# A change to a kernel

A Trainium2 kernel in raw Bass. Each change is traced through the code before it is run; then its result is given, and at the end why.

## The inputs

From the reference program:

~~~python
D_MODEL = 1024
BATCH = 1
SEQ = 128
DEPTH = 2
DEC_BATCH = 1
DEC_SEQ = 1024
PAST_LEN = 128
GRID_W = 64
HEAD_DIM = 64
H_ATTN = 6
KV_ATTN = 2
H_MLSTM = 4
H_NBHD = 6
D_FF = 4 * D_MODEL
Q_BLOCK = 128
MLSTM_CHUNK = 64
NA_ROWS = 8
NA_COLS = 16
ROPE_THETA = 10000.0
EPS = 1e-6
N_MOD = 6
W_ATTN = H_ATTN * HEAD_DIM
W_KV = KV_ATTN * HEAD_DIM
W_MLSTM = H_MLSTM * HEAD_DIM
W_NBHD = H_NBHD * HEAD_DIM
MIX_WIDTH = W_ATTN + W_MLSTM + W_NBHD
N_GATES = 4 * H_MLSTM
IN_SPLITS = (W_ATTN, W_KV, W_KV, W_MLSTM, W_MLSTM, W_MLSTM, W_MLSTM, N_GATES, W_NBHD, W_NBHD, W_NBHD)
IN_WIDTH = sum(IN_SPLITS)
kernel_name = "hybrid_diffusion_gqa_mlstm_natten_step"
~~~

The reference program's inputs, by name, type and shape:

~~~text
x_prompt: float32 [1, 128, 1024]
x_sample: float32 [1, 1024, 1024]
c: float32 [1, 1024]
cache_k_attn: float32 [1, 2, 128, 2, 64]
cache_v_attn: float32 [1, 2, 128, 2, 64]
cache_k_nbhd: float32 [1, 2, 128, 6, 64]
cache_v_nbhd: float32 [1, 2, 128, 6, 64]
state_mlstm_C: float32 [1, 2, 2, 4, 64, 64]
state_mlstm_n: float32 [1, 2, 2, 4, 64]
state_mlstm_m: float32 [1, 2, 2, 4]
c_ctx: float32 [1024]
w_ada: float32 [2, 1024, 6144]
b_ada: float32 [2, 6144]
g_pre_mix: float32 [2, 1024]
g_post_mix: float32 [2, 1024]
g_pre_ffn: float32 [2, 1024]
g_post_ffn: float32 [2, 1024]
w_in: float32 [2, 1024, 2832]
q_norm_attn: float32 [2, 64]
k_norm_attn: float32 [2, 64]
mlstm_gate_bias: float32 [2, 16]
mlstm_out_norm: float32 [2, 4, 64]
nbhd_rel_bias: float32 [2, 6, 15, 31]
w_out: float32 [2, 1024, 1024]
w_ffn_up: float32 [2, 1024, 4096]
w_ffn_down: float32 [2, 4096, 1024]
~~~

## The kernel

This version passes the check below. Parts that the changes do not touch are left out, as marked.

~~~python
from contextlib import ExitStack
import concourse.bass as bass
import concourse.mybir as mybir
import numpy as np
ALU = mybir.AluOpType
ACT = mybir.ActivationFunctionType
AX = mybir.AxisListType
F32 = mybir.dt.float32
F32R = mybir.dt.float32r
P = 128
D = 1024
KD = D // P
DEPTH = 2
LAT = 8
NT = LAT + 1
PROMPT = LAT
TOK = NT * P
PROMPT_SLOT = 8
CTX_SLOT = 9
NSLOT = 10
HD = 64
GRID_W = 64
ROWS = 16
NA_ROWS = 8
NA_COLS = 16
# ... lines 26 to 35 left out
N_CTX = P
TABLE_AT = (0, N_CTX + 3 * P, 2 * N_CTX + 5 * P)
TABLE = 3 * N_CTX + 7 * P
CW = 3 * P
# ... lines 40 to 47 left out
    index = np.full((P, TABLE), (2 * NA_ROWS - 1) * (2 * NA_COLS - 1), np.int64)
# ... lines 49 to 64 left out
    ident = np.eye(P, dtype=f)
# ... lines 66 to 70 left out
    for half, x in enumerate((pos // GRID_W, pos % GRID_W)):
# ... lines 72 to 88 left out
    spread = np.zeros((P, P), f)
# ... lines 90 to 108 left out
        self.eng, self.sem, self.n = eng, sem, 0
# ... lines 110 to 113 left out
def build(nc, I, O):
    sems = {}
    with ExitStack() as ctx:
        sem_stack = ExitStack()
        dve_step = act_step = pool_step = None
        def sem(name):
            if name not in sems:
                sems[name] = sem_stack.enter_context(nc.semaphore(name))
            return sems[name]
        def open_section():
            nonlocal dve_step, act_step, pool_step
            dve_step = Steps(nc.vector, sem("dve_steps"))
            act_step = Steps(nc.scalar, sem("act_steps"))
            pool_step = Steps(nc.gpsimd, sem("pool_steps"))
        def close_section():
            numbers = sorted(s.num for s in sems.values())
            first = 0
            for i, n in enumerate(numbers):
                if i + 1 == len(numbers) or numbers[i + 1] != n + 1:
                    nc.all_engine_barrier(sems_to_clear=range(numbers[first], n + 1))
                    first = i + 1
            sem_stack.close()
            sems.clear()
        names = {}
        def sb(name, shape, stack=ctx, dtype=F32):
            names[name] = names.get(name, 0) + 1
            return stack.enter_context(nc.sbuf_tensor(f"{name}_{names[name]}", shape, dtype))
# ... lines 141 to 144 left out
        ps = ctx.enter_context(nc.psum_tensor("ps", [P, 8, 512], F32))
        psf = ps[:, :, :].rearrange("p b n -> p (b n)")
# ... lines 147 to 160 left out
        og_dram = dram("b_output_gate", (P, NT * 256))
        ident = sb("ident_sb", [P, P])
# ... lines 163 to 179 left out
        mix = sb("mix", [P, NT, D])
        mix_flat = mix[:, :, :].rearrange("p t n -> p (t n)")
        mix_turned = mix_flat[:, 0:6 * TOK].rearrange("p (k n) -> p k n", n=TOK)
# ... lines 183 to 186 left out
        ring_at = nc.sbuf_base
# ... lines 188 to 193 left out
        outside = rows_at_lo2[:, 0:TABLE]
# ... lines 195 to 204 left out
        a_V = gate_flat[:, 2304:3584].rearrange("p (t n) -> p t n", n=P)
        a_ctx_k = gate_flat[:, 3584:3712]
        late_stores = ctx.enter_context(nc.semaphore("late_stores"))
        mix_r = nc.alloc_sbuf_tensor_at("mix_rounded", [P, NT, D], F32R, offset=mix_at)
        stack_at = aligned(nc.sbuf_base)
        def rounded_at(name, shape, offset):
            return nc.alloc_sbuf_tensor_at(name, shape, F32R, offset=offset)
        def plain_at(name, n, offset):
            return nc.alloc_sbuf_tensor_at(name, [P, n], F32, offset=offset)
        a_KH = rounded_at("a_kT_high", [P, 2, NSLOT * P], stack_at)
        a_KL = rounded_at("a_kT_low", [P, 2, NSLOT * P], stack_at + 4 * 2560)
        A_KEEPS = 2 * 2560
        C_SET = 2 * TOK + 3 * 2560 + NSLOT * P
        second = plain_at("c_second_set", C_SET, stack_at)
        c_sets = [
            (rounded_at("c_q0", [P, 2, TOK], hT_at + 4 * 6 * TOK), rounded_at("c_k_high0", [P, 2, NSLOT * P], w_raw_at),
             rounded_at("c_k_low0", [P, 2, NSLOT * P], ring_at + 4 * 3584), gate_flat[:, 0:1280], ring_flat[:, 0:2560]),
            (rounded_at("c_q1", [P, 2, TOK], stack_at), rounded_at("c_k_high1", [P, 2, NSLOT * P], stack_at + 4 * 2304),
             rounded_at("c_k_low1", [P, 2, NSLOT * P], stack_at + 4 * 4864), second[:, 7424:8704], second[:, 8704:11264]),
        ]
        c_sets.append(c_sets[0][:4] + (gate_flat[:, 1280:3840],))
        c_sets = [(q, kh, kl, v.rearrange("p (t n) -> p t n", n=P), t.rearrange("p (j n) -> p j n", j=2)) for q, kh, kl, v, t in c_sets]
# ... lines 227 to 257 left out
            def _(sp):
                for k, t in (("ident", ident[:, :]), ("causal", causal_given), ("row_select", select_given),
                             ("chunk_tables", chunk_tables[:, :]),
                             ("bias_select", bias_select[:, :, :])):
                    sp.dma_start(t, I[k]).then_inc(sem("constants_loaded"), 16)
                sp.wait_ge(sem("constants_loaded"), 5 * 16)
            @block.gpsimd
            def _(pool):
                pool.memset(ones[:, :], 1.0)
                pool.memset(small[:, :], 0.0)
                pool.memset(minus_half[:, :], -0.5)
            @block.scalar
            def _(act):
                act.dma_start(condT[:, :, :], I["condT"]).then_inc(sem("cond_loaded"), 16)
                act.wait_ge(sem("cond_loaded"), 16)
                act.activation(cond_e[:, :, :], condT[:, :, 0:2], ACT.Exp, scale=-1.0).then_inc(sem("cond_exp"), 1)
            @block.vector
            def _(dve):
                step = Steps(dve, sem("silu_steps"))
                dve.wait_ge(sem("cond_exp"), 1)
                step(dve.tensor_scalar(cond_e[:, :, :], cond_e[:, :, :], 1.0, None, ALU.add))
                step(dve.reciprocal(cond_e[:, :, :], cond_e[:, :, :]))
                step(dve.tensor_tensor(condT[:, :, 0:2], condT[:, :, 0:2], cond_e[:, :, :], ALU.mult))
                dve.wait_ge(sem("constants_loaded"), 5 * 16)
                step(dve.tensor_copy(ident_r[:, :], ident[:, :]))
                step(dve.tensor_copy(causal[:, :, :], causal_given))
                step(dve.tensor_copy(row_select[:, :, :, :], select_given))
        close_section()
        for l in range(DEPTH):
            w_in = I["w_in"][l].rearrange("(k p) n -> p k n", p=P)
            def load_output_weights(sp, k, loaded):
                w_out, slot = I["w_out"][l], w_raw[:, k % 3, :]
                if k % KD < 3:
                    sp.dma_start(slot[half(0)], w_out[k % KD * HD:(k % KD + 1) * HD, :]).then_inc(loaded, 16)
                    sp.dma_start(slot[half(1)], w_out[(3 + k % KD) * HD:(4 + k % KD) * HD, :]).then_inc(loaded, 16)
# ... lines 293 to 302 stand in the diff
                    sp.dma_start(kl[half(j), j].bitcast(F32), c_kl_dram[pair, j]).then_inc(loaded, 16)
                sp.dma_start(v[:, 0:NT, :], c_v_dram[pair]).then_inc(loaded, 16)
                sp.dma_start(v[:, CTX_SLOT, :], I["cache_v_nbhd"][l, :, pair * P:(pair + 1) * P]).then_inc(loaded, 16)
            C_LOADS, C_TABLE_LOADS = 6 * 16, 2 * 16
# ... lines 307 to 317 left out
            def mask_tables(pool, pair, done):
                for j in range(2):
                    a = pool.tensor_tensor(c_sets[pair][4][:, j, :], c_sets[pair][4][:, j, :], outside, ALU.add)
                a.then_inc(done, 1)
# ... lines 322 to 336 left out
                def sem(self, name):
                    return sem(f"{self.tag}_{name}")
# ... lines 339 to 435 left out
                        def _(sp):
                            for c in range(mods.ring):
                                mods.load(sp, c)
                            mods.load_rows(sp)
                            for t in range(NT):
                                if t == AHEAD:
                                    for c in range(mods.ring, mods.n * KD):
                                        mods.load(sp, c)
                                sp.dma_start(x[:, t, :], x_tile(t, x_given)).then_inc(sem(f"in_x_loaded{t}"), 16)
                            for p in range(3):
                                load_projection(sp, l, p, sem("next_w_loaded"))
                            sp.wait_ge(sem("next_w_loaded"), 16 * 4)
                        @block.tensor
                        def _(pe):
                            for v in range(2):
                                for k in range(KD):
                                    mods.multiply_piece(pe, v * KD + k)
                                mods.add_bias(pe, v)
                            for v in range(2):
                                mods.turn_row(pe, v)
                            for t in range(NT):
                                pe.wait_ge(sem("in_normed"), t + 1)
                                if t >= 2:
                                    pe.wait_ge(sem("in_modulated_dve"), t - 1)
                                    pe.wait_ge(sem("in_modulated_act"), t - 1)
                                for k in range(KD):
                                    mm = pe.transpose(turned_to(t, k), x[:, t, k * P:(k + 1) * P], ident[:, :])
                                mm.then_inc(sem("in_turned"), 1)
# ... lines 464 to 491 left out
                        def _(pool):
                            mods.clear_rows(pool)
                            for t in range(NT):
                                pool.wait_ge(sem("in_squared"), t + 1)
                                pool_step(pool.tensor_scalar(rstd[:, t:t + 1], ssq[:, t:t + 1], 1.0 / D, EPS, ALU.mult, ALU.add))
                                pool.tensor_tensor(rstd[:, t:t + 1], rstd[:, t:t + 1], minus_half[:, 0:1], ALU.pow).then_inc(sem("in_rstd"), 1)
# ... lines 498 to 516 left out
            def half(j):
                return slice(j * HD, (j + 1) * HD)
            def high_parts(act, src, q=None, k=None, scale=1.0):
                for j in range(2):
                    if q is not None:
                        a = act.mul(q[half(j), j], src[half(j)], scale)
                    else:
                        act.copy(k[half(j), j], src[half(j)])
                        a = act.copy(k[half(1 - j), j], src[half(j)])
                return a
            def low_parts(dve, src, q=None, k=None, k_low=None, scale=1.0):
                for j in range(2):
                    if q is not None:
                        a = dve.scalar_tensor_tensor(q[half(1 - j), j], src[half(j)], scale, q[half(j), j].bitcast(F32), ALU.mult, ALU.subtract)
                    else:
                        a = dve.tensor_tensor(k_low[half(j), j], src[half(j)], k[half(j), j].bitcast(F32), ALU.subtract)
                return a
            def unit_operands(q, k, k_low, j, segments):
                return (q[:, j], [(k[:, j, a:z], k_low[:, j, a:z], c) for a, z, c in segments])
# ... lines 536 to 550 stand in the diff
# ... lines 551 to 558 left out
# ... lines 559 to 577 stand in the diff
# ... lines 578 to 586 left out
                    def apply(p):
                        pair = (2 * p, 2 * p + 1)
                        nk = units[2 * p]["n"] // P
# ... lines 590 to 594 left out
                        for k in range(nk):
                            for j, i in enumerate(pair):
                                pe.matmul(out_p(p)[half(j), :], units[i]["v"][k], PT[:, i % 4, k * P:(k + 1) * P],
                                          start=(k == 0), stop=(k == nk - 1))
                        pe.wait_ge(rden_spread, p + 1)
# ... lines 600 to 611 stand in the diff
# ... lines 612 to 617 left out
                def scalar(act):
# ... lines 619 to 634 left out
                    for p in range(nu // 2):
# ... lines 636 to 639 left out
# ... lines 640 to 645 stand in the diff
                        u = units[i]
# ... lines 647 to 660 left out
                    for p in range(nu // 2):
# ... lines 662 to 664 left out
# ... lines 665 to 670 stand in the diff
                return tensor, scalar, vector
            def strip_attention(tag, units, own):
                nu = len(units)
                n_keys = 4 * P
                P_sb = sb(f"{tag}_probs", [P, 4, n_keys], own)
                PT = sb(f"{tag}_probsT", [P, 2, n_keys], own)
                spread, rden_T = c_spread, c_rden_T
# ... lines 678 to 767 left out
                def vector(dve):
# ... lines 769 to 797 left out
                    for p in range(nu // 2):
# ... lines 799 to 803 left out
                        if p >= 1:
# ... lines 805 to 816 stand in the diff
                C_FIRST = first_job[NA + NB]
                scaled = [NA + NB + c for c in range(9) if c % 3 == 2]
                split_jobs = [q for q, (kind, p, n) in enumerate(jobs) if kind == "piece" and p >= NA + NB and (p - NA - NB) % 3]
                turns, place_of = [], {}
# ... lines 821 to 832 left out
# ... lines 833 to 838 stand in the diff
                    cos = sb("cos_sb", [P, LAT, HD], own)
                    sin = sb("sin_sb", [P, LAT, HD], own)
# ... lines 841 to 844 left out
                    work = sb("p_work", [P, 2560 + 4 * CW + 3 * CW], own)
# ... lines 846 to 858 left out
                    OG = mix[:, :, 512:784]
# ... lines 860 to 893 left out
# ... lines 894 to 899 stand in the diff
                        return ps[:, 4 + i % 2, 0:CW]
                    def stage_of(q):
                        return stage[:, staged.index(q) % 4, :]
# ... lines 903 to 911 left out
                    with nc.Block() as block:
                        @block.sync
                        def _(sp):
# ... lines 915 to 918 left out
                                    sp.wait_ge(sem("p_evicted"), q + 1)
# ... lines 920 to 923 left out
                                    sp.wait_ge(sem("p_turned_copied"), i + 1)
                                    to = (b_k_dram if p < NA + 2 else b_v_dram)[:, 3 * n:3 * n + 3, (p - NA) % 2 * P:(p - NA) % 2 * P + P]
                                    sp.dma_start(to, stage_t[:, i % 3, :].rearrange("t (a c) -> t a c", a=3)).then_inc(sem(f"p_turned_stored{i % 3}"), 16)
                            def store_piece(p):
# ... lines 928 to 930 left out
                                elif p >= NA + NB:
                                    c = p - NA - NB
                                    pair, stored = c // 3, sem(f"p_strips_stored{c % 2}")
                                    if c % 3 == 0:
                                        sp.wait_ge(sem("p_turned_copied"), place_of["rows", (pair, 2)] + 1)
                                        v = strips[:, (c + 1) % 2, 1, :].rearrange("p (t n) -> p t n", n=P)
# ... lines 937 to 943 stand in the diff
                                        store_c_queries(sp, pair, high, low, last)
                                    else:
                                        store_c_keys(sp, pair, high, low, 0, TOK, last)
                                        sp.wait_ge(sem("p_turned_copied"), place_of["prompt", pair] + 1)
# ... lines 948 to 959 left out
                            for p in range(len(pieces)):
                                if p + 3 < len(pieces):
                                    sp.wait_ge(sem("piece_lo"), p + 1)
                                    load_projection(sp, l, p + 3, sem(f"p_loaded{p % 3}"))
                                if p == 4:
                                    sp.wait_ge(sem("b_gates_cleared"), 1)
                                    for d in range(2):
                                        sp.dma_start(m_in[32 * d:32 * d + 4, 0:1], I["state_m"][l, d]).then_inc(sem("b_m0_loaded"), 16)
                                    sp.wait_ge(sem("c_ctx_low"), 3)
                                    for pair in range(3):
# ... lines 970 to 975 stand in the diff
                                    sp.dma_start(O["new_v_attn"][l], a_V[:, PROMPT_SLOT, :]).then_inc(sem("p_rest_stored"), 16)
                                    sp.wait_ge(sem("b_stabiliser_done"), 1)
                                    for d in range(2):
# ... lines 979 to 986 stand in the diff
                            sp.wait_ge(sem("p_k_stored"), 3 * 16)
                            for s in range(4):
                                sp.wait_ge(sem(f"p_stage_stored{s}"), 16 * sum(1 for x, q in enumerate(staged) if x % 4 == s and keeps_columns(jobs[q][1])))
                            for s in range(3):
                                sp.wait_ge(sem(f"p_turned_stored{s}"), 16 * sum(1 for i in range(3 * NA, len(turned_jobs)) if i % 3 == s))
# ... lines 992 to 997 stand in the diff
                                if q >= 4:
                                    pe.wait_ge(sem("p_evicted"), q - 3)
                                if q - 4 in split_jobs:
                                    pe.wait_ge(sem("p_lowered"), split_jobs.index(q - 4) + 1)
                            def columns(q, p, n):
                                if n == 0:
                                    pe.wait_ge(sem("piece_lo"), p + 1)
# ... lines 1005 to 1011 left out
                                mm.then_inc(sem("p_projected"), 1)
# ... lines 1013 to 1021 left out
                                mm.then_inc(sem("p_projected"), 1)
                            def turn(i, what, x):
                                if i >= 2:
                                    pe.wait_ge(sem("p_turned_copied"), i - 1)
                                if what == "job":
                                    pe.wait_ge(sem("p_evicted"), x + 1)
                                    blocks = [stage_of(x)[:, m * P:(m + 1) * P] for m in range(3)]
# ... lines 1029 to 1035 stand in the diff
                                    blocks = [k_prompt]
                                for m, block_ in enumerate(blocks):
                                    mm = pe.transpose(turned_to(i)[:, m * P:(m + 1) * P], block_, ident[:, :])
# ... lines 1039 to 1047 left out
                                    pe.wait_ge(sem("a_keys_low"), e - 1)
                                elif e == 0:
                                    pe.wait_ge(sem("b_columns_copied"), 1)
                                    pe.wait_ge(sem("a_rotated"), NT)
# ... lines 1052 to 1067 left out
                            def turn_columns():
                                pe.wait_ge(sem("b_rows_ready"), 1)
                                for q in range(4):
                                    pe.transpose(ps[:, 6, q * P:(q + 1) * P], in_order[:, q, :], ident[:, :])
                                for d in range(2):
                                    r = slice(64 * d, 64 * d + 64)
# ... lines 1074 to 1079 stand in the diff
                                else:
# ... lines 1081 to 1092 left out
                                elif q == AT_LIMITS:
# ... lines 1094 to 1099 stand in the diff
                                if p >= 3:
                                    act.wait_ge(sem(f"p_loaded{p % 3}"), 16 * projection_loads(p))
# ... lines 1102 to 1108 stand in the diff
                                if kind == "gates":
                                    act.copy(OG[:, p, :], bank(q, 272)).then_inc(sem("p_evicted"), 1)
                                elif p < NA + NB:
                                    x = staged.index(q)
                                    if x >= 4 and staged[x - 4] in turned_jobs:
                                        act.wait_ge(sem("p_turned"), turned_jobs.index(staged[x - 4]) + 1)
                                    if stage_stores_before(x):
                                        act.wait_ge(sem(f"p_stage_stored{x % 4}"), 16 * stage_stores_before(x))
                                    act.mul(stage_of(q), bank(q, CW), SCALE if NA <= p < NA + 2 else 1.0).then_inc(sem("p_evicted"), 1)
# ... lines 1118 to 1121 left out
                                        act.wait_ge(sem("a_rotated"), NT)
# ... lines 1123 to 1132 left out
                                    a.then_inc(sem("p_evicted"), 1)
# ... lines 1134 to 1137 left out
                            def take_turned(i, what, x):
# ... lines 1139 to 1143 left out
                                    act.copy(k_natural, turned_to(i)[:, 0:P]).then_inc(sem("p_turned_copied"), 1)
# ... lines 1145 to 1148 left out
                                    act.copy(to, rows).then_inc(sem("p_turned_copied"), 1)
# ... lines 1150 to 1163 left out
                                act.copy(to, rows).then_inc(sem("p_turned_copied"), 1)
                            def keys_high(e):
                                act.wait_ge(sem("a_keys_turned"), e + 1)
# ... lines 1167 to 1172 stand in the diff
                            act.copy(og_hi[:, :, :], og_raw).then_inc(sem("og_hi"), 1)
                            for q, (kind, p, n) in enumerate(jobs):
# ... lines 1175 to 1180 left out
                                if q in AT_CTX:
                                    pair = AT_CTX.index(q)
                                    act.wait_ge(sem("c_ctx_turned"), pair + 1)
# ... lines 1184 to 1189 stand in the diff
                                    act.activation(e1, e1, ACT.Ln, bias=1.0).then_inc(sem("b_gate_ln"), 1)
                                elif q == AT_EXP:
# ... lines 1192 to 1195 left out
                                    act.activation(dec, dec, ACT.Exp).then_inc(sem("b_exponentials"), 1)
# ... lines 1197 to 1208 stand in the diff
                                slot = w_raw[:, p % 3, :]
                                pool_step(pool.tensor_scalar(slot, slot, SCALE, None, ALU.mult))
                                pool.sem_inc(sem("p_w_scaled"), 1)
# ... lines 1212 to 1223 left out
                            for t in range(NT + 2):
# ... lines 1225 to 1227 left out
                                        pool.wait_ge(sem("a_rotated"), u - 1)
# ... lines 1229 to 1232 left out
                                    pool.wait_ge(sem("p_turned_copied"), 3 * NA - 2 + t // 3)
# ... lines 1234 to 1241 left out
                                if t == NT - 2:
                                    piece_low(NA + 2)
                            for p in range(NA + 3, len(pieces)):
# ... lines 1245 to 1250 stand in the diff
                            dve.wait_ge(sem("a_rotary_loaded"), 32)
# ... lines 1252 to 1260 left out
                                    dve.sem_inc(sem("a_rotated"), 1)
# ... lines 1262 to 1270 left out
                                dve.sem_inc(sem("a_rotated"), 1)
# ... lines 1272 to 1282 left out
                            dve.wait_ge(sem("p_evicted"), GATES_DONE)
# ... lines 1284 to 1350 left out
                            dve.sem_inc(sem("b_columns_copied"), 1)
# ... lines 1352 to 1354 left out
                                dve.wait_ge(sem("p_evicted"), q + 1)
# ... lines 1356 to 1361 left out
                                a.then_inc(sem("p_lowered"), 1)
# ... lines 1363 to 1368 left out
                                dve.sem_inc(sem("b_output_gate"), 1)
                            for q in range(C_FIRST, len(jobs)):
# ... lines 1371 to 1374 left out
                                if q in AT_KEYS:
                                    e = AT_KEYS.index(q)
# ... lines 1377 to 1439 stand in the diff
                    units = []
                    for pair in range(3):
                        Q, KH, KL, V, tables = c_sets[pair]
                        for s in [PROMPT] + list(range(LAT)):
                            for j in range(2):
                                strip = slice(s * P, (s + 1) * P)
                                out = mix_turned[:, 3 + pair, :]
                                if s == PROMPT:
                                    segments, vs, nk, table, out = [(s * P, (s + 1) * P, 0)], [s], P, None, out[:, strip]
                                else:
                                    first, end = strip_window(s)
                                    nk = N_CTX + (end - first) * P
                                    segments = [(CTX_SLOT * P, (CTX_SLOT + 1) * P, 0), (first * P, end * P, N_CTX)]
                                    vs = [CTX_SLOT] + list(range(first, end))
# ... lines 1454 to 1456 left out
                                q, keys = unit_operands(Q[:, :, strip], KH, KL, j, segments)
# ... lines 1458 to 1816 left out
                                sp.wait_ge(sem("piece_lo"), i - 2)
# ... lines 1818 to 1842 left out
                                    sp.wait_ge(sem("piece_lo"), N_PIECES - 2 + p)
# ... lines 1844 to 1880 left out
                                pe.wait_ge(sem("piece_lo"), s + 1)
# ... lines 1882 to 1897 left out
                                pe.wait_ge(sem("piece_lo"), s + 1)
# ... lines 1899 to 1912 left out
                                pe.wait_ge(sem("piece_lo"), s + 1)
# ... lines 1914 to 2025 left out
                                pool.tensor_tensor(w_lo[:, i % 3, :], raw[:, i % 3, :], w_hi[:, i % 3, :].bitcast(F32), ALU.subtract).then_inc(sem("piece_lo"), 1)
# ... lines 2027 to 2103 left out
            open_section()
            if l == 0:
# ... lines 2106 to 2115 stand in the diff
            close_section()
            open_section()
# ... lines 2118 to 2138 left out
    index, _ = neighbourhood_tables()
# ... lines 2140 to 2171 left out
~~~

## The check

Each version is built for the chip and then run in the instruction-level simulator with its race detector on. The run must end, and the outputs must be finite and agree with the reference within bounds. A version can fail by a data race, a semaphore race, a deadlock, NaN or inf, wrong values, a read of memory that it has not written, or a refusal by the build. The simulator fills memory that was never written with NaN and refuses most reads of bytes that still belong to an earlier tile.

## Change 1, to the kernel above

~~~diff
--- before.py
+++ after.py
@@ -293,10 +293,15 @@
                 else:
                     r = 640 + (k % KD - 3) * P if k % KD < 6 else 384 + (k % KD - 6) * P
                     sp.dma_start(slot, w_out[r:r + P, :]).then_inc(loaded, 16)
-            def load_c(sp, pair, loaded, tables_loaded):
-                q, kh, kl, v, tables = c_sets[pair]
+            def load_c_tables(sp, pair, tables_loaded):
+                tables = c_sets[pair][4]
                 for j in range(2):
                     sp.dma_start(tables[:, j, :], I["bias_tables"][l, 2 * pair + j]).then_inc(tables_loaded, 16)
+            def load_c(sp, pair, loaded, tables_loaded):
+                load_c_tables(sp, pair, tables_loaded)
+                load_c_operands(sp, pair, loaded)
+            def load_c_operands(sp, pair, loaded):
+                q, kh, kl, v, _ = c_sets[pair]
                 sp.dma_start(q[:, :, :].bitcast(F32), c_q_dram[pair].rearrange("j p t -> p j t")).then_inc(loaded, 16)
                 sp.dma_start(kh[:, :, :].bitcast(F32), c_kh_dram[pair].rearrange("j p t -> p j t")).then_inc(loaded, 16)
                 for j in range(2):
@@ -536,15 +541,20 @@
             def clear_low(pool, k_low):
                 for j in range(2):
                     pool_step(pool.memset(k_low[half(1 - j), j].bitcast(F32), 0.0))
-            def attention(tag, units, own, n_keys):
+            def attention(tag, units, queries, n_turned, at, n_keys, counts):
                 nu = len(units)
                 P_sb = hflat[:, 0:2 * n_keys].rearrange("p (a n) -> p a n", a=2)
                 PT = hflat[:, 2 * n_keys:6 * n_keys].rearrange("p (a n) -> p a n", a=4)
-                spread = sb(f"{tag}_rden_spread", [P, 2, 2, HD], own)
-                rden_T = sb(f"{tag}_rdenT", [P, 2, P], own)
+                work = plain_at(f"{tag}_work_{l}", 4 * P, at)
+                spread = work[:, 0:2 * P].rearrange("p (a j d) -> p a j d", a=2, j=2)
+                rden_T = work[:, 2 * P:4 * P].rearrange("p (a n) -> p a n", a=2)
                 nmax = small[:, 64:68]
                 den = small[:, 68:72]
                 rden = small[:, 72:76]
+                def q_turned(i):
+                    return ps[:, (2, 4)[(i - n_turned) % 2], 0:3 * P].rearrange("p (m n) -> p m n", m=3)
+                def turned_in(p):
+                    return [i for i in (n_turned + 2 * p, n_turned + 2 * p + 1) if i < NT]
                 groups, count = [], [0, 0]
                 for i, u in enumerate(units):
                     g0 = []
@@ -559,19 +569,35 @@
                 turned, out_done = sem(f"{tag}_probs_turned"), sem(f"{tag}_out_done")
                 rden_spread, rden_turned, rden_copied = sem(f"{tag}_rden_spread"), sem(f"{tag}_rden_turned"), sem(f"{tag}_rden_copied")
                 def S(i, a, b):
-                    return psf[:, i % 2 * 1536 + a:i % 2 * 1536 + b]
+                    at = i % 2 * 1536
+                    if units[i]["n"] == P:
+                        at = (1, 5)[i % 2] * 512
+                    return psf[:, at + a:at + b]
                 def PTp(i, k, z):
                     at = (i % 2 * 3 + k // 3) * 512 + k % 3 * P
                     return psf[:, at:at + (z - k) * P]
                 def out_p(p):
-                    return ps[:, 6 + p % 2, 0:P]
+                    return ps[:, 6 + p % 2, p % 2 * 2 * P:p % 2 * 2 * P + P]
                 def rden_p(p):
-                    return ps[:, 6 + p % 2, P:2 * P]
+                    return ps[:, 6 + p % 2, p % 2 * 2 * P + P:p % 2 * 2 * P + 2 * P]
                 def tensor(pe):
+                    def turn_queries(i):
+                        if i >= n_turned + 2:
+                            pe.wait_ge(sem("a_q_low"), i - 1)
+                        for m in range(3):
+                            mm = pe.transpose(q_turned(i)[:, m, :], mix[:, i - 1, m * P:(m + 1) * P], ident[:, :])
+                        mm.then_inc(sem("a_q_turned"), 1)
                     def scores(i):
-                        if i >= 2:
+                        if i == 0:
+                            pe.wait_ge(sem("p_evicted"), counts["bank1"] + 1)
+                            pe.wait_ge(sem("p_lowered"), counts["bank1_split"])
+                        elif i == 1:
+                            pe.wait_ge(sem("p_turned_copied"), counts["turns"] - 1)
+                        else:
                             for gi, e, n, a, b in units[i - 2]["groups"]:
                                 pe.wait_ge(copied[e], n)
+                        if i % 6 == 0:
+                            pe.wait_ge(sem("a_q_low"), NT if i else 1)
                         stacked = units[i]["q"]
                         for k_hi, k_lo, c0 in units[i]["keys"]:
                             at = S(i, c0, c0 + k_hi.shape[1])
@@ -600,12 +626,19 @@
                         pe.transpose(rden_p(p), spread[:, p % 2, :, :].rearrange("p j d -> p (j d)"), ident[:, :]).then_inc(rden_turned, 1)
                     scores(0)
                     scores(1)
+                    pe.wait_ge(sem("p_evicted"), counts["jobs"])
+                    pe.wait_ge(sem("p_lowered"), counts["split"])
+                    pe.wait_ge(sem("p_turned_copied"), counts["turns"])
                     for p in range(nu // 2):
                         turn(2 * p)
                         turn(2 * p + 1)
                         for i in (2 * p + 2, 2 * p + 3):
                             if i < nu:
                                 scores(i)
+                        for i in turned_in(p):
+                            turn_queries(i)
+                        if p == 0:
+                            pe.wait_ge(sem("a_q_low"), n_turned)
                         apply(p)
                 def copy_groups(eng, e, i):
                     for gi, ge, n, a, b in units[i]["groups"]:
@@ -640,6 +673,9 @@
                         for i in (2 * p + 2, 2 * p + 3):
                             if i < nu:
                                 exp(i)
+                        for i in turned_in(p):
+                            act.wait_ge(sem("a_q_turned"), i + 1)
+                            high_parts(act, q_turned(i), q=queries(i)).then_inc(sem("a_q_high"), 1)
                     take_rden(nu // 2 - 1)
                 def vector(dve):
                     def maximum(i):
@@ -665,6 +701,11 @@
                         for i in (2 * p + 2, 2 * p + 3):
                             if i < nu:
                                 maximum(i)
+                        for i in turned_in(p):
+                            dve.wait_ge(sem("a_q_high"), i + 1)
+                            low_parts(dve, q_turned(i), q=queries(i)).then_inc(sem("a_q_low"), 1)
+                        if p == 1:
+                            dve.wait_ge(sem("p_og_stored"), 16)
                         if p >= 1:
                             output(p - 1)
                     output(nu // 2 - 1)
@@ -805,12 +846,17 @@
                             output(p - 1)
                     output(nu // 2 - 1)
                 return tensor, scalar, vector
-            def project():
+            def project_and_attend():
                 pieces = PIECES
                 NA, NB = len(A_PIECES), len(B_PIECES)
                 jobs = [("piece", p, n) for p in range(NA) for n in range(3)] + [("gates", t, 0) for t in range(NT)]
-                jobs += [("piece", p, n) for p in range(NA, len(pieces)) for n in range(3)]
+                jobs += [("piece", p, n) for p in range(NA, len(pieces) - 2) for n in range(3)]
+                KEY_PIECE, QUERY_PIECE = len(pieces) - 2, len(pieces) - 1
+                jobs += [("piece", p, n) for p, n in ((KEY_PIECE, 0), (KEY_PIECE, 1), (QUERY_PIECE, 0), (QUERY_PIECE, 1), (KEY_PIECE, 2), (QUERY_PIECE, 2))]
                 first_job = [jobs.index(("piece", p, 0)) for p in range(len(pieces))]
+                last_job = [jobs.index(("piece", p, 2)) for p in range(len(pieces))]
+                LO0_FREE = jobs.index(("piece", QUERY_PIECE, 0)) + 1
+                AT_QUERIES = (57, len(jobs) - 3, len(jobs) - 3, len(jobs) - 2, len(jobs) - 1)
                 GATES_DONE = 3 * NA + NT
                 staged = [q for q, (kind, p, n) in enumerate(jobs) if kind == "piece" and p < NA + NB]
                 turned_jobs = [q for q, (kind, p, n) in enumerate(jobs) if kind == "piece" and p < NA + 4]
@@ -833,6 +879,7 @@
                 AT_CTX = (3, 6, 9)
                 AT_KEYS = (46, 49, 52, 55)
                 KEY_TILES = ((0, 1, 2), (3, 4, 5), (6, 7, 8), (CTX_SLOT,))
+                TILES = [PROMPT] + list(range(LAT))
                 with ExitStack() as own:
                     og_hi = sb("p_og_hi", [P, KD, 272], own, F32R)
                     og_lo = sb("p_og_lo", [P, KD, 272], own, F32R)
@@ -894,6 +941,26 @@
                     MT_high = rounded_at(f"b_stabiliser_high_{l}", [P, P], gate_at + 4 * (NT * 24 + 256))
                     MT_low = rounded_at(f"b_stabiliser_low_{l}", [P, P], gate_at + 4 * (NT * 24 + 256 + P))
                     FORWARD, BACKWARD = slice(0, 64), slice(64, P)
+                    q_ring = rounded_at(f"a_q_ring_{l}", [P, 4, 2, 3, P], ring_at)
+                    q_own = rounded_at(f"a_q_own_{l}", [P, 5, 2, 3, P], stack_at + 4 * A_KEEPS)
+                    after_queries = stack_at + 4 * (A_KEEPS + 5 * 6 * P)
+                    def queries(i):
+                        return q_ring[:, i - 1] if 1 <= i <= 4 else q_own[:, max(0, i - 4)]
+                    units = []
+                    for i, t in enumerate(TILES):
+                        for g_, n in ((g_, n) for g_ in range(3) for n in range(2)):
+                            if t == PROMPT:
+                                segments, vs, nk = [(t * P, (t + 1) * P, 0)], [t], P
+                            else:
+                                segments = [(0, 512, 0), (512, 1024, 512), (CTX_SLOT * P, (CTX_SLOT + 1) * P, 1024)]
+                                vs, nk = list(range(LAT)) + [CTX_SLOT], 9 * P
+                            q, keys = unit_operands(queries(i)[:, :, g_, :], a_KH, a_KL, n, segments)
+                            units.append({"q": q, "keys": keys, "n": nk, "v": [a_V[:, x, half(n)] for x in vs], "tile": i,
+                                          "out": mix_turned[:, g_, t * P:(t + 1) * P]})
+                    counts = {"jobs": len(jobs), "split": len(split_jobs), "turns": len(turns),
+                            "bank1": max(q for q in range(len(jobs)) if q % 4 == 1)}
+                    counts["bank1_split"] = sum(1 for q in split_jobs if q <= counts["bank1"])
+                    attend_tensor, attend_scalar, attend_vector = attention("attn_a", units, queries, len(AT_QUERIES), after_queries, 9 * P, counts)
                     def bank(q, n):
                         return ps[:, q % 4, 0:n]
                     def turned_to(i):
@@ -937,7 +1004,7 @@
                                         sp.dma_start(c_v_dram[pair], v).then_inc(stored, 16)
                                         sp.dma_start(O["new_v_nbhd"][l, :, pair * P:(pair + 1) * P], v[:, PROMPT, :]).then_inc(stored, 16)
                                         return
-                                    sp.wait_ge(sem("p_lowered"), split_jobs.index(first_job[p]) + 3)
+                                    sp.wait_ge(sem("p_lowered"), split_jobs.index(last_job[p]) + 1)
                                     last = late_stores if p + 1 == len(pieces) else stored
                                     high, low = (strips_r[:, (c + 1) % 2, a, :].bitcast(F32) for a in range(2))
                                     if c % 3 == 2:
@@ -970,6 +1037,9 @@
                                         store_c_keys(sp, pair, ctx_hi[:, pair, :].bitcast(F32), ctx_lo[:, pair, :].bitcast(F32), TOK, P, sem("c_ctx_stored"))
                                 if p >= 1:
                                     store_piece(p - 1)
+                                if p == NA + NB + 6:
+                                    sp.wait_ge(sem("b_output_gate"), NT)
+                                    sp.dma_start(og_dram.rearrange("p (t n) -> p t n", t=NT), OG[:, :, 0:256]).then_inc(sem("p_og_stored"), 16)
                                 if p == NA + NB + 2:
                                     sp.wait_ge(sem("a_rotated"), NT)
                                     sp.dma_start(O["new_k_attn"][l], mix[:, PROMPT, 384:512]).then_inc(sem("p_rest_stored"), 16)
@@ -979,8 +1049,6 @@
                                         sp.dma_start(O["new_m"][l, d], m_out[32 * d:32 * d + 4, PROMPT:NT]).then_inc(sem("p_rest_stored"), 16)
                                         for part, rows in enumerate((MT_high, MT_low)):
                                             sp.dma_start(stabiliser_dram[part, d].rearrange("t h s -> (t h) s"), rows[64 * d:64 * d + 36, :].bitcast(F32)).then_inc(sem("p_rest_stored"), 16)
-                            sp.wait_ge(sem("b_output_gate"), NT)
-                            sp.dma_start(og_dram.rearrange("p (t n) -> p t n", t=NT), OG[:, :, 0:256]).then_inc(late_stores, 16)
                             store_piece(len(pieces) - 1)
                             sp.wait_ge(sem("p_rest_stored"), 8 * 16)
                             sp.wait_ge(sem("c_ctx_stored"), 18 * 16)
@@ -992,6 +1060,15 @@
                             for s in range(2):
                                 sp.wait_ge(sem(f"p_strips_stored{s}"), 16 * sum(strip_stores(c) for c in range(s, 8, 2)))
                             sp.wait_ge(sem("a_ctx_loaded"), 32)
+                            sp.wait_ge(sem("p_og_stored"), 16)
+                            sp.wait_ge(sem("b_columns_copied"), 1)
+                            sp.wait_ge(sem("attn_a_scores_ready"), 1)
+                            sp.dma_start(outside, I["outside"]).then_inc(sem("c_tables_loaded"), 16)
+                            load_c_operands(sp, 0, sem("c_loaded"))
+                            sp.wait_ge(sem("attn_a_scores_ready"), 6 * 5)
+                            load_c_tables(sp, 0, sem("c_tables_loaded"))
+                            sp.wait_ge(sem("c_loaded"), C_LOADS)
+                            sp.wait_ge(late_stores, 64 * (l + 1))
                         @block.tensor
                         def _(pe):
                             def free(q):
@@ -1029,7 +1106,7 @@
                                 elif what == "rows":
                                     pair, e = x
                                     c = 3 * pair
-                                    pe.wait_ge(sem("p_evicted"), first_job[NA + NB + c] + 3)
+                                    pe.wait_ge(sem("p_evicted"), last_job[NA + NB + c] + 1)
                                     blocks = [strips[:, (c + 1) % 2, 0, (3 * e + m) * P:(3 * e + m + 1) * P] for m in range(3)]
                                 else:
                                     pe.wait_ge(sem("k_prompt_copied"), x + 1)
@@ -1074,6 +1151,14 @@
                                     if d == 1:
                                         pe.wait_ge(sem("b_columns_turned"), 1)
                                     pe.matmul(ps[:, 7, 64 + d * 64:64 + d * 64 + 4 * NT], ones[r, :], dec_placed[r, :], start=True, stop=True).then_inc(sem("b_columns_turned"), 1)
+                            def turn_queries(i):
+                                if i >= 2:
+                                    pe.wait_ge(sem("a_q_low"), i - 1)
+                                else:
+                                    pe.wait_ge(sem("a_keys_low"), 3 + i)
+                                for m in range(3):
+                                    mm = pe.transpose(ps[:, 6 + i % 2, m * P:(m + 1) * P], mix[:, TILES[i], m * P:(m + 1) * P], ident[:, :])
+                                mm.then_inc(sem("a_q_turned"), 1)
                             for q, (kind, p, n) in enumerate(jobs):
                                 if kind == "gates":
                                     gates(q, p)
@@ -1094,6 +1179,11 @@
                                     spread_limits()
                                 elif q == AT_COLUMNS:
                                     turn_columns()
+                                for i, at in enumerate(AT_QUERIES):
+                                    if at == q:
+                                        turn_queries(i)
+                            pe.wait_ge(sem("a_low_cleared"), 1)
+                            attend_tensor(pe)
                         @block.scalar
                         def _(act):
                             def piece_high(p):
@@ -1102,7 +1192,7 @@
                                 if p in scaled:
                                     act.wait_ge(sem("p_w_scaled"), scaled.index(p) + 1)
                                 if p >= 2:
-                                    act.wait_ge(sem("p_projected"), first_job[p - 2] + 3)
+                                    act.wait_ge(sem("p_projected"), last_job[p - 2] + 1)
                                 act.copy(w_hi[:, p % 2, :], w_raw[:, p % 3, :]).then_inc(sem("piece_hi"), 1)
                             def evict(q, kind, p, n):
                                 act.wait_ge(sem("p_projected"), q + 1)
@@ -1167,6 +1257,9 @@
                                 n = len(KEY_TILES[e]) * P
                                 at = KEY_TILES[e][0] * P
                                 high_parts(act, ps[:, 6 + e % 2, 0:n], k=a_KH[:, :, at:at + n]).then_inc(sem("a_keys_high"), 1)
+                            def queries_high(i):
+                                act.wait_ge(sem("a_q_turned"), i + 1)
+                                high_parts(act, ps[:, 6 + i % 2, 0:384].rearrange("p (m n) -> p m n", m=3), q=queries(i)).then_inc(sem("a_q_high"), 1)
                             piece_high(0)
                             piece_high(1)
                             act.wait_ge(sem("og_loaded"), 16)
@@ -1184,6 +1277,11 @@
                                     act.copy(ctx_hi[:, pair, :], ps[:, 6, 0:P]).then_inc(sem("c_ctx_high"), 1)
                                 if q in AT_KEYS:
                                     keys_high(AT_KEYS.index(q))
+                                for i, at in enumerate(AT_QUERIES):
+                                    if at == q:
+                                        if i:
+                                            act.wait_ge(sem("p_projected"), LO0_FREE)
+                                        queries_high(i)
                                 if q == AT_LOG:
                                     act.wait_ge(sem("b_gate_abs"), 1)
                                     act_step(act.activation(e1, e1, ACT.Exp, scale=-1.0))
@@ -1197,12 +1295,13 @@
                                 elif AT_SIGMOID <= q < AT_SIGMOID + NT:
                                     t = q - AT_SIGMOID
                                     act.activation(OG[:, t, 0:256], OG[:, t, 0:256], ACT.Exp, scale=-1.0).then_inc(sem("b_sigmoid_exp"), 1)
+                            attend_scalar(act)
                         @block.gpsimd
                         def _(pool):
                             def piece_low(p):
                                 pool.wait_ge(sem("piece_hi"), p + 1)
                                 if p >= 2:
-                                    pool.wait_ge(sem("p_projected"), first_job[p - 2] + 3)
+                                    pool.wait_ge(sem("p_projected"), last_job[p - 2] + 1)
                                 pool.tensor_tensor(w_lo[:, p % 2, :], w_raw[:, p % 3, :], w_hi[:, p % 2, :].bitcast(F32), ALU.subtract).then_inc(sem("piece_lo"), 1)
                             def scale_query(p):
                                 pool.wait_ge(sem(f"p_loaded{p % 3}"), 16 * projection_loads(p))
@@ -1245,6 +1344,14 @@
                                 if p + 1 in scaled:
                                     scale_query(p + 1)
                                 piece_low(p)
+                            pool.wait_ge(sem("piece_lo"), len(pieces))
+                            pool.wait_ge(sem("a_rotated"), NT)
+                            clear_low(pool, a_KL)
+                            pool.sem_inc(sem("a_low_cleared"), 1)
+                            pool.wait_ge(sem("attn_a_scores_ready"), 1)
+                            clear_low(pool, c_sets[0][2])
+                            pool.wait_ge(sem("c_tables_loaded"), 16 + C_TABLE_LOADS)
+                            mask_tables(pool, 0, sem("c_tables_ready"))
                         @block.vector
                         def _(dve):
                             dve.wait_ge(sem("a_g_loaded"), 8 * 16)
@@ -1377,63 +1484,11 @@
                                     n, at = len(KEY_TILES[e]) * P, KEY_TILES[e][0] * P
                                     dve.wait_ge(sem("a_keys_high"), e + 1)
                                     low_parts(dve, ps[:, 6 + e % 2, 0:n], k=a_KH[:, :, at:at + n], k_low=a_KL[:, :, at:at + n]).then_inc(sem("a_keys_low"), 1)
-            def mixer_a():
-                TILES = [PROMPT] + list(range(LAT))
-                with ExitStack() as own:
-                    sb("a_keys_stay", [P, A_KEEPS], own)
-                    Q = sb("a_qT", [P, 2, 3, TOK], own, F32R)
-                    KH, KL, V = a_KH, a_KL, a_V
-                    with nc.Block() as block:
-                        @block.sync
-                        def _(sp):
-                            sp.wait_ge(late_stores, 80 * (l + 1))
-                        @block.tensor
-                        def _(pe):
-                            for i, t in enumerate(TILES):
-                                if i >= 4:
-                                    pe.wait_ge(sem("a_q_low"), i - 3)
-                                for m in range(3):
-                                    mm = pe.transpose(ps[:, i % 4, m * P:(m + 1) * P], mix[:, t, m * P:(m + 1) * P], ident[:, :])
-                                mm.then_inc(sem("a_q_turned"), 1)
-                        @block.scalar
-                        def _(act):
-                            for i, t in enumerate(TILES):
-                                act.wait_ge(sem("a_q_turned"), i + 1)
-                                high_parts(act, ps[:, i % 4, 0:384].rearrange("p (m n) -> p m n", m=3), q=Q[:, :, :, t * P:(t + 1) * P]).then_inc(sem("a_q_high"), 1)
-                        @block.gpsimd
-                        def _(pool):
-                            clear_low(pool, KL)
-                            clear_low(pool, c_sets[0][2])
-                        @block.vector
-                        def _(dve):
-                            for i, t in enumerate(TILES):
-                                dve.wait_ge(sem("a_q_high"), i + 1)
-                                low_parts(dve, ps[:, i % 4, 0:384].rearrange("p (m n) -> p m n", m=3), q=Q[:, :, :, t * P:(t + 1) * P]).then_inc(sem("a_q_low"), 1)
-                    units = []
-                    for t in [PROMPT] + list(range(LAT)):
-                        for g_, n in ((g_, n) for g_ in range(3) for n in range(2)):
-                            if t == PROMPT:
-                                segments, vs, nk = [(t * P, (t + 1) * P, 0)], [t], P
-                            else:
-                                segments = [(0, 512, 0), (512, 1024, 512), (CTX_SLOT * P, (CTX_SLOT + 1) * P, 1024)]
-                                vs, nk = list(range(LAT)) + [CTX_SLOT], 9 * P
-                            q, keys = unit_operands(Q[:, :, g_, t * P:(t + 1) * P], KH, KL, n, segments)
-                            units.append({"q": q, "keys": keys, "n": nk, "v": [V[:, x, half(n)] for x in vs],
-                                          "out": mix_turned[:, g_, t * P:(t + 1) * P]})
-                    tensor, scalar, vector = attention("attn_a", units, own, 9 * P)
-                    with nc.Block() as block:
-                        block.tensor(tensor)
-                        block.scalar(scalar)
-                        block.vector(vector)
-                        @block.sync
-                        def _(sp):
-                            sp.dma_start(outside, I["outside"]).then_inc(sem("c_tables_loaded"), 16)
-                            load_c(sp, 0, sem("c_loaded"), sem("c_tables_loaded"))
-                            sp.wait_ge(sem("c_loaded"), C_LOADS)
-                        @block.gpsimd
-                        def _(pool):
-                            pool.wait_ge(sem("c_tables_loaded"), 16 + C_TABLE_LOADS)
-                            mask_tables(pool, 0, sem("c_tables_ready"))
+                                for i, at in enumerate(AT_QUERIES):
+                                    if at == q:
+                                        dve.wait_ge(sem("a_q_high"), i + 1)
+                                        low_parts(dve, ps[:, 6 + i % 2, 0:384].rearrange("p (m n) -> p m n", m=3), q=queries(i)).then_inc(sem("a_q_low"), 1)
+                            attend_vector(dve)
             def mixer_c():
                 with ExitStack() as own:
                     sb("c_second_set_stays", [P, C_SET], own)
@@ -2106,10 +2161,7 @@
                 input_norm()
                 close_section()
                 open_section()
-            project()
-            close_section()
-            open_section()
-            mixer_a()
+            project_and_attend()
             close_section()
             open_section()
             mixer_c()
~~~

### Trace

1. Hunks in order.
- `load_c` splits into `load_c_tables` and `load_c_operands`.
- `attention` takes `queries, n_turned, at, counts`. `spread` and `rden_T` become 512 words at a fixed address. Prompt scores move to banks 1 and 5, `out_p`/`rden_p` move columns in bank 7, and late query turns use banks 2 and 4.
- `project_and_attend` reorders the last six jobs and adds `last_job`, `LO0_FREE` and `AT_QUERIES`.
- `q_ring` is placed at `ring_at`, and `q_own` at `stack_at + 4 * A_KEEPS`.
- `og_dram` is stored earlier on `p_og_stored`. `late_stores` goes from 80 to 64 per layer.
- SP and Pool gain the c-set 0 loads, clears and mask. `mixer_a` goes, with its section barrier.

2. Job numbers. Widths 384+128+128 give NA = 5. 256·3 give NB = 6, the gates being the 272-wide job (`og_hi` is [P, KD, 272]). C has 9 pieces, so 20 in all. Jobs: 15 + 9 + 13·3 + 6 = 69. C starts at 42. The tail is 63 (K,0), 64 (K,1), 65 (Q,0), 66 (Q,1), 67 (K,2), 68 (Q,2), with K = piece 18 and Q = piece 19. Then `AT_QUERIES` = (57, 66, 66, 67, 68), and `LO0_FREE` = 65 + 1 = 66.

3. Do the waits that used `first_job + 3` still hold? `last_job[18]` = 67 and `last_job[19]` = 68. The weight reuse waits name pieces up to 17, so they are unchanged. `store_piece` waits `split_jobs.index(last_job[p]) + 1`, which covers all three jobs in either interleaving. These close.

4. PE and deadlock in the tail. PE turns query 1 (bank 7, waits `a_keys_low` 4) and query 2 (bank 6, waits `a_q_low` 1) after job 66. Query 0 came at job 57 after `a_keys_low` 3; the key sets come at 46 to 55. Query 3 waits `a_q_low` 2 and query 4 waits 3. ScalarE and VectorE serve 1 and 2 at q = 66 before moving on, and job 67 needs only `p_evicted` 64. No cycle shows.

5. PSUM at the hand-over. Unit 0 uses bank 1, whose last job is 65, and waits `p_evicted` 66 and `bank1_split`. Unit 1 uses bank 5 and waits all turns but the last. Before the first probability turn all jobs, splits and turns are awaited. Queries 5 and 6 then take banks 2 and 4; 7 waits `a_q_low` 6 and 8 waits 7 for the same banks. `apply(0)` waits `a_q_low` 5, which frees banks 6 and 7. Unit 6 waits `a_q_low` 9 before banks 0 to 2 are written. Consistent.

6. Do outputs overwrite natural queries in `mix`? The first outputs are prompt strips at words 1024, 2176 and 3328, inside tiles 1, 2 and 3. VectorE runs `low_parts` for queries 7 and 8 before `output(0)` at p = 1, so every turn has been consumed. The gate columns 512:784 are guarded by `dve.wait_ge(sem("p_og_stored"), 16)`. Closed by those two lines.

7. `hT`. The first exponential writes `hflat` after unit 0's scores, which PE issues after job 68. The Trainium skill states that matmuls start and complete in program order, so the projection's reads of `hT` are over.

8. `q_ring`. Each query has 2·3·128 = 768 words, so queries 1 to 4 cover ring words 0:768, 768:1536, 1536:2304 and 2304:3072. ScalarE writes 1 and 2 at q = 66 after `act.wait_ge(sem("p_projected"), LO0_FREE)`. What does that wait add? `evict(66)` waits `p_projected` 67, and if it stands before this block in the loop, as its place suggests, a wait for 66 does nothing.

9. Who still reads the low weight in slot 0? Piece 18 has 18 % 2 = 0, so `w_lo[:, 0, :]` belongs to the key piece. Its last matmul is job 67, not job 65. In the old order, the first Q job meant that all three K jobs were done; in the order K0 K1 Q0 Q1 K2 Q2 it does not. If the name `LO0_FREE` means this slot, it claims that slot 0 is free at 66 while job 67 still has to read it. Jobs 0 to 66 being projected says nothing of job 67, which PE issues right after the two query turns that release ScalarE.

10. Does `q_ring` overlap that slot? The ring's layout (lines 188 to 193) is left out. Known: c-set 0's low keys begin at ring word 3584 and end at 6144 = 6·1024, and the guard's own name may tie these writes to low slot 0. If low slot 0 lies in words 0:1536, ScalarE's `act.mul` of queries 1 and 2 and PE's weight loads of job 67 touch the same bytes with no wait between. Query 3 comes after `evict(67)`, so it is clear of slot 0.

11. `q_own` and the fixed work area. `q_own` covers words 5120:8960 of the stack, and `spread`/`rden_T` 8960:9472. `own` begins with 2176 + 2176 + 512 + 512 words, then unseen ones, then `p_work` of 5248, whose `4 * CW + 3 * CW` looks like `stage` and `stage_t`. The removed block boundary ordered SP's stage stores before these writes. The only printed wait on the stores of the last fills is SP's final `p_stage_stored` wait. SP's next load hands that order to Pool, not to ScalarE or VectorE. `p_og_stored` does not supply it for their first writes either: VectorE waits for it only at p = 1, and ScalarE not at all. Lines 841 to 858 hide the exact bytes: a second possible overlap, not proved.

12. SP and Pool tail. C operands follow `attn_a_scores_ready` 1 and tables follow 30, that is tiles 0 to 4, the users of `q_own[0]` and `q_ring`. Low keys at 3584 lie past 3072. `clear_low` writes the other partition halves from the load. `mask_tables` waits 16 + 32 = 48, the total of its three loads. The og store at p = 17 comes after the last weight load (p = 16); where `b_output_gate` falls in the job order is not printed.

13. Weighing. Synchronisation through semaphores and banks holds where visible. The riskiest new access is ScalarE's write of queries 1 and 2 into the ring, under a wait one K job too early, which the reordered tail makes empty. Next comes reuse of the project's scratch without its former barrier. Both would be met as unordered accesses to the same SBUF, before any value is compared. The forecast is a data race, with doubt because the layouts are hidden.

Verdict before the run: it fails with a data race (chance of passing: 34 in 100).

### Result

The version passed the check. It also gave the right result on a Trainium2 chip.

## Why change 1 passed

A near version failed with a data race:

~~~text
PsumBankConflict: PSUM bank conflict (core 0): PE WRITE(ps) and the earlier DVE READ(ps) both use PSUM bank 6, partitions 0-31, and nothing orders them: the earlier instruction is DVE instruction #206 and engine PE is only synchronized with DVE instructions through #199.
Prior Instruction I-5924 : DVE TensorTensor wait:S[a_keys_high]>=3 out=[dt.float32r@a_kT_low_55_set+768:[[2560, 64], [1, 384]]] in=[dt.float32@ps_set+3072:[[4096, 64], [1, 384]], dt.float32@a_kT_high_54_set+768:[[2560, 64], [1, 384]]] op=AluOpType.subtract 
[cut]
~~~

From that version to this one:

~~~diff
--- before.py
+++ after.py
@@ -1155,4 +1155,6 @@
                                 if i >= 2:
                                     pe.wait_ge(sem("a_q_low"), i - 1)
+                                else:
+                                    pe.wait_ge(sem("a_keys_low"), 3 + i)
                                 for m in range(3):
                                     mm = pe.transpose(ps[:, 6 + i % 2, m * P:(m + 1) * P], mix[:, TILES[i], m * P:(m + 1) * P], ident[:, :])
~~~

The place to check is query 0. After job 57 it is turned into `ps[:, 6 + i % 2, ...]`, so bank 6. Key set e = 2 uses `ps[:, 6 + e % 2, 0:n]`, also bank 6, and VectorE reads it in `low_parts`.

The near version lacked `pe.wait_ge(sem("a_keys_low"), 3 + i)`. Its message fits exactly. DVE #206 waits `a_keys_high` >= 3, reads `ps_set+3072` = 6·512 and writes at +768 = 6·128, where tiles (6, 7, 8) start: set e = 2, j = 0. PE was synchronised with DVE only through #199. The printed wait `pe.wait_ge(sem("a_keys_low"), e - 1)` gives at most 2 at e = 3, so e = 2 stayed uncovered. The message shows PE WRITE to bank 6; that it was query 0's transpose is likely, since only that wait was added.

Now query 0 waits for 3, and query 1 for 4, covering e = 3 in bank 7. Before the change queries used banks 0 to 3 in `mixer_a`, after `close_section()` and its all-engine barrier.

The rule, from the message and the Trainium skill's PSUM page: two engines on one bank and quadrant must be ordered. The run found no race in the `q_ring` or scratch reuse; the printed lines do not give why.

The trace in hindsight. Steps 9 and 10 carried the wrong verdict. Step 9's count is right: piece 18 uses `w_lo[:, 0, :]` until job 67, while queries 1 and 2 follow job 66. Step 10 then took the name `LO0_FREE` and 6144 = 6·1024 as evidence that ring words 0:1536 are that slot. No printed line puts it there, and step 10 itself said "If". Step 13 turned that condition into a forecast.

Step 11 did the same for scratch, admitting "not proved". The passing version showed neither fault in the simulator or as a wrong result on the chip; whether the bytes are disjoint or ordered some other way is not shown.

Step 4 quoted the deciding waits, but only against deadlock. It did not pair query 0 with key set e = 2 in bank 6, or query 1 with e = 3 in bank 7. The printed bank expressions and `3 + i` would have shown that this new risk was closed. Step 4 was also wrong that job 67 needs only `p_evicted` 64: job 63 is in `split_jobs`, so PE also waits `p_lowered` for it. That wait names an earlier job, so the finding of no cycle stands.

To carry over. When work moves into PSUM banks that an earlier loop used in turn, find the last reader of each bank and check that the new writer's semaphore count covers it. An overlap inferred from a variable's name is not a fault until the printed addresses show it.
